# A change to a kernel

A Trainium2 kernel in Tile. Each change is traced through the code before it is run; then its result is given, and at the end why.

## The inputs

From the reference program:

~~~python
D_MODEL = 1024
BATCH = 1
SEQ = 1024
DEPTH = 1
GRID_W = 64
Q_BLOCK = 128
ROPE_THETA = 10000.0
EPS = 1e-6
H_A = 8
QK_NOPE = 64
QK_ROPE = 32
V_DIM_A = 64
Q_LORA = 256
KV_LORA = 128
H_B = 8
KV_B = 2
HD_B = 64
D_FF = 4 * D_MODEL
PLE_DIM = 256
IN_SPLITS = [Q_LORA, KV_LORA + QK_ROPE, H_B * HD_B, KV_B * HD_B, KV_B * HD_B, D_MODEL, D_MODEL]
D_IN = sum(IN_SPLITS)
kernel_name = "hybrid_mla_axial_gqa_gated_block"
_drawn_inputs = setup_inputs
def setup_inputs(seed: int = 0) -> dict:
    key = jax.random.key(seed)
    ks = jax.random.split(key, 24)
    f32 = jnp.float32
    def w(k, shape, fan_in):
        return jax.random.normal(k, shape, f32) * (fan_in ** -0.5)
    def gain(k, shape):
        return 1.0 + 0.05 * jax.random.normal(k, shape, f32)
    L = DEPTH
    return {
        "x": jax.random.normal(ks[0], (BATCH, SEQ, D_MODEL), f32),
        "p": jax.random.normal(ks[1], (DEPTH, BATCH, SEQ, PLE_DIM), f32),
        "g_mix": gain(ks[2], (L, D_MODEL)),
        "w_in": w(ks[3], (L, D_MODEL, D_IN), D_MODEL),
        "g_qa": gain(ks[4], (L, Q_LORA)),
        "w_qb": w(ks[5], (L, Q_LORA, H_A * (QK_NOPE + QK_ROPE)), Q_LORA),
        "g_kva": gain(ks[6], (L, KV_LORA)),
        "w_kvb": w(ks[7], (L, KV_LORA, H_A * (QK_NOPE + V_DIM_A)), KV_LORA),
        "g_qn": gain(ks[8], (L, HD_B)),
        "g_kn": gain(ks[9], (L, HD_B)),
        "w_oa": w(ks[10], (L, H_A * V_DIM_A, D_MODEL), H_A * V_DIM_A),
        "w_ob": w(ks[11], (L, H_B * HD_B, D_MODEL), H_B * HD_B),
        "w_o": w(ks[12], (L, D_MODEL, D_MODEL), D_MODEL),
        "g_mlp": gain(ks[13], (L, D_MODEL)),
        "w_up": w(ks[14], (L, D_MODEL, D_FF), D_MODEL),
        "w_down": w(ks[15], (L, D_FF, D_MODEL), D_FF),
        "g_ple": gain(ks[16], (L, D_MODEL)),
        "w_ple_gate": w(ks[17], (L, D_MODEL, D_MODEL), D_MODEL),
        "w_ple": w(ks[18], (L, PLE_DIM, D_MODEL), PLE_DIM),
        "g_final": gain(ks[19], (D_MODEL,)),
    }
def setup_inputs(seed=0):
    import zlib
    import numpy as np
    out = dict(_drawn_inputs(seed))
    spreads = {}
    factors = {'g_mix': 8.0,
     'g_qa': 8.0,
     'g_kva': 8.0,
     'g_qn': 8.0,
     'g_kn': 8.0,
     'g_ple': 200.0,
     'g_mlp': 5.852,
     'p': 3.418,
     'w_ple_gate': 4.874,
     'w_ple': 3.408}
    for name, (base, spread) in spreads.items():
        noise = np.random.default_rng([zlib.crc32(name.encode()), seed]).standard_normal(out[name].shape)
        drawn = base * np.exp(spread * noise) if base else spread * noise
        out[name] = __import__('jax').numpy.asarray(drawn.astype(out[name].dtype))
    for name, factor in factors.items():
        out[name] = (out[name] * factor).astype(out[name].dtype)
    return out
~~~

## The kernel

This version passes the check below. Parts that the changes do not touch are left out, as marked.

~~~python
from contextlib import ExitStack
import numpy as np
import concourse.bass as bass
from concourse import mybir
from concourse.masks import make_identity
from concourse._compat import with_exitstack
F32 = mybir.dt.float32
F32R = mybir.dt.float32r
BF16 = mybir.dt.bfloat16
F16 = mybir.dt.float16
U32 = mybir.dt.uint32
AF = mybir.ActivationFunctionType
ALU = mybir.AluOpType
AX = mybir.AxisListType
PSUM = bass.MemoryType.PSUM
P = 128
S = 1024
D = 1024
NS = S // P
# ... lines 20 to 43 stand in the diff
LE = [1, 1, 0, 1]
# ... lines 45 to 51 stand in the diff
HA, NOPE, ROPE, DVA = 8, 64, 32, 64
QKA = NOPE + ROPE
QL, KVL = 256, 128
HB, KVB, HDB = 8, 2, 64
DFF = 4096
PLE = 256
C_KV = QL
C_QB = QL + KVL + ROPE
C_KB = C_QB + HB * HDB
C_GATE = C_KB + 2 * KVB * HDB
SCALE_A = -float(QKA) ** -0.5
SCALE_B = -float(HDB) ** -0.5
@with_exitstack
def hybrid_block_kernel(ctx: ExitStack, tc, x, p, g_mix, w_in, g_qa, w_qb, g_kva, w_kvb, g_qn, g_kn,
                        w_oa, w_ob, w_o, g_mlp, w_up, w_down, g_ple, w_ple_gate, w_ple, g_final,
# ... lines 67 to 70 left out
    w_in, w_qb, w_kvb, w_oa, w_ob, w_o = w_in[0], w_qb[0], w_kvb[0], w_oa[0], w_ob[0], w_o[0]
    w_up, w_down, w_ple_gate, w_ple = w_up[0], w_down[0], w_ple_gate[0], w_ple[0]
    cpool = ctx.enter_context(tc.tile_pool(name="cpool", bufs=1))
    wpool = ctx.enter_context(tc.tile_pool(name="wpool", bufs=2))
    bpool = ctx.enter_context(tc.tile_pool(name="bpool", bufs=8))
    tp = ctx.enter_context(tc.tile_pool(name="tp", bufs=2))
    pstack = ctx.enter_context(ExitStack())
    def psum_pools(name, na, nb):
        pstack.close()
        return [pstack.enter_context(tc.tile_pool(name=f"ps{x}{name}", bufs=n, space=PSUM, reuse_waits="tile"))
                for x, n in (("A", na), ("B", nb))]
    psA, psB = psum_pools("z", 2, 4)
    def sub(o, a, b):
        dve.tensor_tensor(o, a, b.bitcast(F32), ALU.subtract)
    def big(name, shape, dt=F32R):
        return bpool.tile(shape, dt, tag="big", name=name)
    def bank(name):
        return psB.tile([P, 512], F32, tag="b1", name=name)
    def bank2(name):
        t = psA.tile([P, 2, 512], F32, tag="b2", name=name)
        return t.rearrange("p a b -> p (a b)")
    def raw_tile(name, shape):
        return wpool.tile(shape, F32, tag="raw", name=f"raw_{name}")
    def load_split(name, src, shape, pool_=None, tag="w", eng=dve):
        q = wpool if pool_ is None else pool_
        raw = raw_tile(name, shape)
        for dst, s in src(raw):
            nc.sync.dma_start(dst, s)
        hi = q.tile(shape, F32R, tag=tag + "H", name=f"hi_{name}")
        act.copy(hi, raw)
        lo = q.tile(shape, F32R, tag=tag + "L", name=f"lo_{name}")
        eng.tensor_tensor(lo, raw, hi.bitcast(F32), ALU.subtract)
        return hi, lo
    def w_tile(name, w, r0, nr, c0, ncol, **kw):
        def src(raw):
            return [(raw, w[r0:r0 + nr * P, c0:c0 + ncol].rearrange("(k p) c -> p k c", p=P))]
        return load_split(name, src, [P, nr, ncol], **kw)
    def mm3(ps, pairs):
        n = len(pairs)
        for i, (ah, al, bh, bl) in enumerate(pairs):
            pe.matmul(ps, ah, bh, start=(i == 0), stop=False)
            pe.matmul(ps, ah, bl, start=False, stop=False)
            pe.matmul(ps, al, bh, start=False, stop=(i == n - 1))
    ident = cpool.tile([P, P], F32, name="ident")
    make_identity(nc, ident)
    mhalf = cpool.tile([P, 8], F32, name="mhalf")
# ... lines 117 to 123 stand in the diff
    kpe_rows = cpool.tile([P, NS, ROPE], F32, name="kpe_rows")
    sums = cpool.tile([P, HA + HB, NS], F32, name="sums")
    gmax = cpool.tile([P, 2], F32, name="gmax")
    back = cpool.tile([P, 6], F32, name="back")
    gates_d = tc.dram_tile([16, P, S], F32, name="gates_d")
    rs_d = tc.dram_tile([8, 2, 2, 512], F32, name="rs_d")
    o_d = tc.dram_tile([4, 2, P, 512], F32, name="o_d")
    vstack = ctx.enter_context(ExitStack())
    vp = vstack.enter_context(tc.tile_pool(name="vp", bufs=1, reuse_waits="tile"))
    Vb = vp.tile([P, NS, KVB, HDB * 2], F16, name="Vb")
    zstack = ctx.enter_context(ExitStack())
    zp = zstack.enter_context(tc.tile_pool(name="zp", bufs=2, reuse_waits="tile"))
    gqa_b = zp.tile([P, QL], F32, name="gqa_b", bufs=1)
    gkva_b = zp.tile([P, KVL], F32, name="gkva_b", bufs=1)
    gqn_b = zp.tile([P, HDB], F32, name="gqn_b", bufs=1)
    gkn_b = zp.tile([P, HDB], F32, name="gkn_b", bufs=1)
    cosb = zp.tile([P, NS, HDB], F32, name="cosb", bufs=1)
    sinb = zp.tile([P, NS, HDB], F32, name="sinb", bufs=1)
    def gain(q, name, src):
        t = q.tile([P, D], F32, tag="gain", name=name, bufs=1)
# ... lines 144 to 153 left out
        act.activation(scratch, src, AF.Square, accum_out=ssq)
# ... lines 155 to 162 left out
    def norm_cols(name, xn, dh, dl, c0, pair=True):
# ... lines 164 to 172 left out
    def rope_b(name, rows, g, s, nh):
        w = nh * HDB
        r3 = rows.rearrange("p (h c) -> p h c", h=nh)
        sq = zp.tile([P, 512], F32, tag="ra", name=f"sq_{name}", bufs=1)
        act.activation(sq[:, :w], rows, AF.Square)
        ssq = tp.tile([P, 8], F32, tag="hss", name=f"hs_{name}")
        dve.reduce_sum(ssq[:, :nh], sq[:, :w].rearrange("p (h c) -> p h c", h=nh), axis=AX.X)
        r = rstd(name, ssq[:, :nh], nh, HDB)
        dve.tensor_tensor(r3, r3, r[:, :nh].unsqueeze(2).broadcast_to([P, nh, HDB]), ALU.mult)
        dve.tensor_tensor(r3, r3, g.unsqueeze(1).broadcast_to([P, nh, HDB]), ALU.mult)
        t1 = zp.tile([P, 512], F32, tag="rc", name=f"t1_{name}", bufs=1)
        dve.tensor_tensor(t1[:, :w].rearrange("p (h c) -> p h c", h=nh), r3,
                          cosb[:, s].unsqueeze(1).broadcast_to([P, nh, HDB]), ALU.mult)
        t2 = zp.tile([P, 512], F32, tag="rb", name=f"t2_{name}", bufs=1)
        q5 = rows.rearrange("p (h a t c) -> p h a t c", h=nh, a=2, t=2)
        t5 = t2[:, :w].rearrange("p (h a t c) -> p h a t c", h=nh, a=2, t=2)
        sb = sinb[:, s].rearrange("p (a t c) -> p a t c", a=2, t=2)
        for a in range(2):
            dve.tensor_tensor(t5[:, :, a], q5[:, :, a, ::-1, :],
                              sb[:, a].unsqueeze(1).broadcast_to([P, nh, 2, 16]), ALU.mult)
        pool.tensor_tensor(rows, t1[:, :w], t2[:, :w], ALU.add)
    def rope_a(name, dst, src, s, nh):
        t1 = tp.tile([P, 4, 32], F32, tag="rd", name=f"a1_{name}", bufs=1)
        t2 = tp.tile([P, 4, 32], F32, tag="re", name=f"a2_{name}", bufs=1)
        s4 = src.rearrange("p h (t c) -> p h t c", t=2)
        cb = cosa[:, s].unsqueeze(1).broadcast_to([P, nh, 2, 16])
        sb = sina[:, s].unsqueeze(1).broadcast_to([P, nh, 2, 16])
        dve.tensor_tensor(t1[:, :nh].rearrange("p h (t c) -> p h t c", t=2), s4, cb, ALU.mult)
# ... lines 201 to 222 stand in the diff
    hH = [big(f"hH{h}", [P, NK, 512]) for h in range(2)]
    hL = [big(f"hL{h}", [P, NK, 512]) for h in range(2)]
    za = big("za", [P, NS, NA], F32)
    def row_mm(name, s, ws, ncol):
        ps = bank(f"z_{name}_{s}")
        h, sl = s // 4, slice((s % 4) * P, (s % 4 + 1) * P)
        mm3(ps[:, :ncol], [(hH[h][:, k, sl], hL[h][:, k, sl]) + ws(k) for k in range(NK)])
        return ps
    def quad(name, w, c0, **kw):
        t = [w_tile(f"{name}_{j}", w, 4 * P * j, 4, c0, 256, **kw) for j in range(2)]
        return lambda k: (t[k // 4][0][:, k % 4], t[k // 4][1][:, k % 4])
    def chunk_a(s):
        act.copy(za[:, s], row_mm("a", s, lambda k: (aH[:, k], aL[:, k]), NA)[:, :NA])
    gmix_b = None
    for s in range(NS):
        xt = zp.tile([P, D], F32, tag="xs", name=f"x{s}", bufs=3)
        nc.sync.dma_start(xt, x[s * P:(s + 1) * P, :])
        if s == 0:
            gmix_b = gain(zp, "gmix_b", g_mix)
        junk = zp.tile([P, D], BF16, tag="junk", name=f"junk{s}", bufs=1)
        norm_rows(f"mix{s}", xt, xt, junk, gmix_b)
        norm_cols(f"mix{s}", xt, hH[s // 4], hL[s // 4], (s % 4) * P, pair=s > 0)
        for u in range(2 * s, 2 * s + 2) if s < 2 else ():
            ks = slice(2 * u, 2 * u + 2)
            raw = zp.tile([P, 2, NA], F32, tag=("zH", "zL")[u % 2], name=f"raw_a{u}")
            nc.sync.dma_start(raw, w_in[2 * u * P:(2 * u + 2) * P, 0:NA].rearrange("(k p) c -> p k c", p=P))
            act.copy(aH[:, ks], raw)
            (dve if u < 2 else pool).tensor_tensor(aL[:, ks], raw, aH[:, ks].bitcast(F32), ALU.subtract)
        if s > 0:
            chunk_a(s - 1)
    for t, src in ((gqa_b, g_qa), (gkva_b, g_kva), (gqn_b, g_qn), (gkn_b, g_kn)):
        nc.sync.dma_start(t, src.broadcast_to(list(t.shape)))
    for t, src in ((cosa, cos_a), (sina, sin_a), (cosb, cos_b), (sinb, sin_b)):
        nc.sync.dma_start(t, src)
    dve.tensor_scalar(gqn_b, gqn_b, SCALE_B, None, op0=ALU.mult)
# ... lines 258 to 280 stand in the diff
    ckvH, ckvL = ckv[:, 0], ckv[:, 1]
    kb_rows = zp.tile([P, NS, KVB * HDB], F32, tag="gain", name="kb_rows", bufs=1)
    kv_k = ckv[:, 2].rearrange("p (a b) -> p a b", a=4)
    cq = big("cq", [P, 4, S])
    qb_rows = big("qb_rows", [P, NS, HB * HDB], F32)
    def lat_rows(s):
        rope_a(f"kpe{s}", kpe_rows[:, s:s + 1], za[:, s, C_KV + KVL:NA].unsqueeze(1), s, 1)
        for nm, c0, w, g in (("cq", 0, QL, gqa_b), ("ck", C_KV, KVL, gkva_b)):
            v = za[:, s, c0:c0 + w]
            junk = zp.tile([P, D], BF16, tag="junk", name=f"junk{nm}{s}", bufs=1)
            r = row_rstd(f"{nm}{s}", v, junk[:, :w], w)
            dve.scalar_tensor_tensor(v, v, r[:, 0:1], g, op0=ALU.mult, op1=ALU.mult)
    def lat_cols(s):
        pt = bank(f"ct{s}")
        for k in range(3):
            pe.transpose(pt[:, k * P:(k + 1) * P], za[:, s, k * P:(k + 1) * P], ident)
        v = pt[:, :256].rearrange("p (k s) -> p k s", k=2)
        sl = slice(s * P, (s + 1) * P)
        act.copy(cq[:, 0:2, sl], v)
# ... lines 300 to 321 stand in the diff
        for i in range(4):
            pe.transpose(pt[:, i * P:(i + 1) * P], kb_rows[:, 4 * h + i], ident)
        sl = slice(512 * h, 512 * (h + 1))
        for v in range(KVB):
            a, b = slice(64 * v, 64 * v + 64), slice(64 - 64 * v, 128 - 64 * v)
            act.copy(Kb[a, 2 * v, sl], pt[a])
            act.copy(Kb[b, 2 * v, sl], pt[a])
            sub(Kb[a, 2 * v + 1, sl], pt[a], Kb[a, 2 * v, sl])
            sub(Kb[b, 2 * v + 1, sl], pt[a], Kb[a, 2 * v, sl])
    qa_rows, Va, kvw = [None, None], [None, None], [None, None]
    qbw = [None, None]
    def prep_qa(g, s, **kw):
        if s == 0:
            qa_rows[g] = big(f"qa_rows{g}", [P, NS, 4, QKA], F32)
            qbw[g] = w_tile(f"qb_{g}", w_qb, 0, 2, 384 * g, 384, **kw)
        wh, wl = qbw[g]
        ps = bank(f"qa{g}_{s}")
        sl = slice(s * P, (s + 1) * P)
        mm3(ps[:, :384], [(cq[:, k, sl], cq[:, 2 + k, sl], wh[:, k], wl[:, k]) for k in range(2)])
        yield
# ... lines 342 to 366 stand in the diff
        sl = slice(s * P, (s + 1) * P)
        mm3(v, [(ckvH[:, sl], ckvL[:, sl], vh, vl)])
        yield
        act.copy(Va[g][:, s, :, 0:64], v)
        dve.tensor_tensor(Va[g][:, s, :, 64:128], v, Va[g][:, s, :, 0:64], ALU.subtract)
    def gate(d, h, q, tag, bufs):
        wh, wl = w_tile(f"g{d}_{h}", w_in, 0, NK, C_GATE + d * P, P)
        ps = bank(f"gt{d}_{h}")
        mm3(ps, [(wh[:, k], wl[:, k], hH[h][:, k], hL[h][:, k]) for k in range(NK)])
# ... lines 376 to 393 stand in the diff
    QT = KT = None
    with tc.tile_pool(name="ap", bufs=2, reuse_waits="tile") as ap:
        def prep_qb(j, h):
            pt = bank(f"qbt{j}_{h}")
            for i in range(4):
                pe.transpose(pt[:, i * P:(i + 1) * P], qb_rows[:, 4 * h + i, 128 * j:128 * (j + 1)], ident)
            yield
            sl = slice(512 * h, 512 * (h + 1))
            for v in range(2):
                a, b = slice(64 * v, 64 * v + 64), slice(64 - 64 * v, 128 - 64 * v)
                slot = 2 * (j % 2) + v
                act.copy(QT[a, slot, sl], pt[a])
                sub(QT[b, slot, sl], pt[a], QT[a, slot, sl])
        def prep_kpe(h):
            nonlocal KT
            if h == 0:
                KT = big("KT", [P, 4, S])
            pt = bank(f"kpt{h}")
            for i in range(4):
                pe.transpose(pt[:ROPE, i * P:(i + 1) * P], kpe_rows[:, 4 * h + i], ident)
            yield
            sl = slice(512 * h, 512 * (h + 1))
            kp = ap.tile([ROPE, 512], F32R, tag="ot", name=f"kp{h}", bufs=OT)
            act.copy(kp, pt[:ROPE])
            for j in range(2):
                act.copy(KT[NOPE:QKA, 2 * j, sl], pt[:ROPE])
                sub(KT[NOPE:QKA, 2 * j + 1, sl], pt[:ROPE], kp)
        def prep_qT(hd, h):
            w = 2 * (hd % 2)
            sl = slice(512 * h, 512 * (h + 1))
            pt = bank(f"qat{hd}_{h}")
            for i in range(4):
                pe.transpose(pt[:QKA, i * P:(i + 1) * P], qa_rows[hd // 4][:, 4 * h + i, hd % 4], ident)
            yield
            act.mul(QT[:QKA, w, sl], pt[:QKA], SCALE_A)
# ... lines 429 to 442 stand in the diff
                if hd < HB:
                    q = QT[:, 2 * ((hd // 2) % 2) + hd % 2, sl]
                    kv = hd // (HB // KVB)
                    pe.matmul(ps[:, ks], q, Kb[:, 2 * kv, ks], start=True, stop=False)
                    pe.matmul(ps[:, ks], q, Kb[:, 2 * kv + 1, ks], start=False, stop=True)
                else:
                    w = 2 * (hd % 2)
                    mm3(ps[:, ks], [(QT[:QKA, w, sl], QT[:QKA, w + 1, sl], KT[:QKA, w, ks], KT[:QKA, w + 1, ks])])
        def values(hd, kt):
            if hd < HB:
                return Vb[:, kt, hd // (HB // KVB)]
            return Va[(hd - HB) // 4][:, kt, (hd - HB) % 4]
        def softmax_tile(g, i):
            hd, qt = g // 2, 4 * (g % 2) + i
            ps = bank2(f"s{hd}_{qt}")
            scores(hd, ps, slice(qt * P, (qt + 1) * P))
            mx = ap.tile([P, 1], F32, tag="mx", name=f"mx{hd}_{qt}", bufs=4)
            e = ap.tile([P, S], F32, tag="P", name=f"p{hd}_{qt}", bufs=EB)
# ... lines 461 to 470 left out
            yield
            hl = ap.tile([P, 2, S], F16, tag="hl", name=f"hl{hd}_{qt}", bufs=HB_)
            if SPLIT:
                act.copy(hl[:, 0, :HX], e[:, :HX])
                dve.tensor_copy(hl[:, 0, HX:], e[:, HX:])
                pool.tensor_tensor(hl[:, 1, :LX], e[:, :LX], hl[:, 0, :LX], ALU.subtract)
                dve.tensor_tensor(hl[:, 1, LX:], e[:, LX:], hl[:, 0, LX:], ALU.subtract)
            else:
                if HE[(4 * g + i) % len(HE)]:
                    act.copy(hl[:, 0], e)
                else:
                    dve.tensor_copy(hl[:, 0], e)
                (pool if LE[(4 * g + i) % len(LE)] else dve).tensor_tensor(hl[:, 1], e, hl[:, 0], ALU.subtract)
            yield
            unit = 2 * g + i // 2
            while unit >= used[0] + NPT:
                yield
            filled.append(4 * g + i)
# ... lines 489 to 496 stand in the diff
            pe.transpose(pt[:8, :P], rs, ident)
            rt = ap.tile([8, P], F32, tag="rt", name=f"rt{e}_{h}", bufs=1)
            act.copy(rt, pt[:8, :P])
            nc.sync.dma_start(rs_d[e, h].rearrange("a (b c) -> (a b) c", c=P), rt)
        osp = [None, None]
        o_pair = {}
        def split_o(e, h):
            n, i = e // 4, e % 4
            if osp[n] is None:
                osp[n] = (big(f"oH{n}", [P, 4, S]), big(f"oL{n}", [P, 4, S]))
            sl = slice(512 * h, 512 * (h + 1))
            if e < 4:
                o = ap.tile([P, 512], F32, tag="oa", bufs=OA, name=f"oa{e}_{h}")
                nc.sync.dma_start(o, o_d[e, h])
            else:
                o = o_pair[e][:, sl]
            bc = ap.tile([P, 512], F32, tag="oa", name=f"bc{e}_{h}", bufs=OA)
            nc.sync.dma_start(bc, rs_d[e, h].unsqueeze(1).broadcast_to([2, 64, 512]))
            (dve if e == 7 else pool).tensor_tensor(o, o, bc, ALU.mult)
            yield
            oh, ol = osp[n]
            u = back[:, e // 2:e // 2 + 1] if e < 4 else back[:, e - 2:e - 1]
            act.mul(oh[:, i, sl], o, u)
            dve.scalar_tensor_tensor(ol[:, i, sl], o, u, oh[:, i, sl].bitcast(F32), op0=ALU.mult, op1=ALU.subtract)
        def finish_group(g, half, av):
            hd, h = g // 2, g % 2
            e = hd // 2
            yield
            t = ap.tile([P, 256], F32, tag="ot", name=f"ot_{g}_{half}", bufs=OT)
            if e not in o_pair:
                o_pair[e] = wpool.tile([P, S], F32, tag=("wH", "wL")[e % 2], name=f"o{e}")
# ... lines 528 to 554 stand in the diff
            next(task)
            later.append(task)
        def settle():
            new = []
            for t in later[::-1] if REV else later:
                if next(t, True) is not True:
                    new.append(t)
            later[:] = new[::-1] if REV else new
        def step(n):
            if n < 4 * NG:
# ... lines 565 to 584 stand in the diff
            hd = g // 2
            av = None
            nf = len(fill[g])
            for t in range(2 * NS):
                half, kt = t // NS, t % NS
                if kt == 0:
                    av = psV.tile([P, 256], F32, tag="av", name=f"av{g}_{half}") if AVB else bank(f"av{g}_{half}")
                old, later[:] = list(later), []
                if not STF:
                    later[:] = old
                    settle()
# ... lines 596 to 607 stand in the diff
                    pe.matmul(av[:, :256], values(hd, kt), PT[(2 * g + half) % NPT][:, n, kt],
                              start=(kt + n == 0), stop=(kt + n == NS))
                if kt == NS - 1:
                    used[0] += 1
# ... lines 612 to 656 stand in the diff
        gmlp_b = gain(op, "gmlp_b", g_mlp)
        for h in range(2):
            for n in range(4):
                cs = slice(256 * n, 256 * (n + 1))
                ws = quad(f"wo{h}_{n}", w_o, 256 * n, **({"pool_": op, "tag": "z"} if n % 2 else {}))
                for s in range(4):
                    xr = op.tile([P, 256], F32, tag="xr", name=f"xr{h}_{n}_{s}", bufs=4)
                    r0 = (4 * h + s) * P
                    nc.sync.dma_start(xr, x[r0:r0 + P, cs])
                    ps = bank(f"wo{h}_{n}_{s}")
                    sl = slice(s * P, (s + 1) * P)
                    mm3(ps[:, :256], [(mH[h][:, k, sl], mL[h][:, k, sl]) + ws(k) for k in range(NK)])
                    dve.tensor_tensor(X[h][:, s, cs], ps[:, :256], xr, ALU.add)
            h2H.append(big(f"h2H{h}", [P, NK, 512]))
            h2L.append(big(f"h2L{h}", [P, NK, 512]))
            for s in range(4):
                xn = op.tile([P, D], F32, tag="xn", name=f"xn2_{h}_{s}")
                norm_rows(f"mlp{h}_{s}", X[h][:, s], xn, xn, gmlp_b)
                norm_cols(f"mlp{h}_{s}", xn, h2H[h], h2L[h], s * P)
    qp = ctx.enter_context(tc.tile_pool(name="qp", bufs=1, reuse_waits="tile"))
    epw = ctx.enter_context(tc.tile_pool(name="epw", bufs=2, reuse_waits="tile"))
# ... lines 678 to 680 left out
    with tc.tile_pool(name="fp", bufs=2, reuse_waits="tile") as fp:
        for b in range(NB):
            u2 = big(f"u2_{b}", [P, 2, 2, S])
            wu = [w_tile(f"up{2 * b + j}", w_up, 0, NK, (2 * b + j) * P, P) for j in range(2)]
            for h, j in ((0, 0), (0, 1), (1, 0), (1, 1)) if b == 0 else ((0, 0), (1, 0), (0, 1), (1, 1)):
                f = 2 * b + j
                wh, wl = wu[j]
# ... lines 688 to 731 left out
    ep = ctx.enter_context(tc.tile_pool(name="ep", bufs=2, reuse_waits="tile"))
    fss = epw.tile([P, NS, 4], F32, name="fss", bufs=1)
    gfin_b = gain(ep, "gfin_b", g_final.unsqueeze(0))
    for h in range(2):
        for n in range(4):
# ... lines 737 to 739 left out
            for s in range(4):
                sl = slice(s * P, (s + 1) * P)
                st = slice((4 * h + s) * P, (4 * h + s + 1) * P)
                pp = bank(f"pp{h}_{n}_{s}")
# ... lines 744 to 782 left out
def kernel(**inputs):
# ... lines 784 to 790 left out
    for name, a in src.items():
        arrays[f"in_{name}_dram"] = a
        args.append(nc.dram_tensor(f"in_{name}_dram", a.shape, mybir.dt.from_np(a.dtype), kind="ExternalInput").ap())
    for i, (shape, dtype) in enumerate(_OUTS):
        dt = mybir.dt.from_np(np.dtype(dtype))
        args.append(nc.dram_tensor(f"out_{i}_dram", shape, dt, kind="ExternalOutput").ap())
# ... lines 797 to 800 left out
~~~

## The check

Each version is built for the chip and then run in the instruction-level simulator with its race detector on. The run must end, and the outputs must be finite and agree with the reference within bounds. A version can fail by a data race, a semaphore race, a deadlock, NaN or inf, wrong values, a read of memory that it has not written, or a refusal by the build. The simulator fills memory that was never written with NaN and refuses most reads of bytes that still belong to an earlier tile. Tile gives a tile its slot at its first write; tiles of one tag take their slots in the order in which the code first writes them, while other ready work may be reordered; a deadlock over slots is found when the kernel is built. The race detector takes semaphore waits and drains, with what follows from them, as order. Queue order serves between TensorE's matmuls and transposes, except in the row-tile case below; on another engine it does not order a compute instruction's write after an earlier compute instruction's read, whatever the distance. It also counts as data races, when nothing orders them, two engines on one PSUM bank and 32-partition quadrant, reads included; two matmuls from different row tiles of one tiling mode into one bank and quadrant; and two Pool instructions in which different Q7 cores both read or both write the same 16 partitions, the cores being counted from each operand's start partition. A wait on an engine's compute instruction covers its earlier compute instructions. Most reads of SBUF or PSUM bytes last written under another tensor's name are refused, padding included.

## Change 1, to the kernel above

~~~diff
--- before.py
+++ after.py
@@ -20,24 +20,24 @@
 NK = D // P
 GRID_W = 64
 THETA = 10000.0
-SPR = 0
+SPR = 48
 LATE = 2
 EB = 3
 HB_ = 4
 NPT = 3
-REV = 1
+REV = 0
 STF = 1
 SA = 2
 AVB = 0
 OA = 2
-SPL = [19, 20, 21, 22, 23, 24, 25, 26, 27, 27, 28, 28, 29, 30]
+SPL = [19, 20, 21, 22, 23, 24, 25, 26, 27, 27, 28, 28, 29, 30, 31]
 MA = 1
-Q0 = 4
+Q0 = 0
 SPLIT = 1
 HX = 384
 LX = 896
 GL = 2
-G0 = 1
+G0 = 5
 QB = 4
 TD = [3]
 HE = [1, 0, 1, 0]
@@ -45,7 +45,17 @@
 OT = 2
 MP = 2
 MY = 1
-SOFF = 3
+TL = {(28, 0): [0], (29, 0): [1], (29, 8): [0], (30, 0): [0], (30, 8): [1], (31, 0): [1], (31, 8): [2], (32, 0): [2, 2]}
+MA = 2
+AD = 0
+KA = 4
+QS = [0,1,2,3,4,5,6,7]
+T8 = 8
+GP = {0: [13], 2: [14], 4: [15]}
+VS = [8, 11, 12]
+KD = 2
+KW = 2
+SOFF = 5
 SP = [0, 4]
 EPS = 1e-6
 PEAK = 15 * float(np.log(2))
@@ -117,7 +127,7 @@
     pool.memset(mhalf, -0.5)
     peak = cpool.tile([P, 1], F32, name="peak")
     pool.memset(peak, PEAK)
-    phalf = cpool.tile([P, 1], F32, name="phalf")
+    phalf = cpool.tile([P, 4], F32, name="phalf")
     pool.memset(phalf, 0.5)
     cosa = cpool.tile([P, NS, 2, 16], F32, name="cosa")
     sina = cpool.tile([P, NS, 2, 16], F32, name="sina")
@@ -201,22 +211,26 @@
         dve.tensor_tensor(t2[:, :nh].rearrange("p h (t c) -> p h t c", t=2), s4[:, :, ::-1, :], sb, ALU.mult)
         pool.tensor_tensor(dst, t1[:, :nh], t2[:, :nh], ALU.add)
     def value_scale(name, cols, unit, n, dst):
-        m = len(cols)
+        m, nk = len(cols), len(cols[0])
         ps = bank2(f"vs_{name}")
-        for k, c in enumerate(cols):
+        for k, c in enumerate(sum(cols, [])):
             pe.transpose(ps[:, k * P:(k + 1) * P], c, ident)
-        q = tp.tile([P, 4], F32, tag="vq", name=f"vq_{name}")
-        act.activation(ps[:, :m * P], ps[:, :m * P], AF.Square, accum_out=q[:, 0:1])
-        dve.tensor_tensor(q[:, 0:1], q[:, 0:1], gmax[:, unit:unit + 1], ALU.mult)
-        dve.tensor_scalar(q[:, 0:1], q[:, 0:1], float(n), 1e-30, op0=ALU.mult, op1=ALU.max)
-        pool.tensor_tensor(q[:, 1:2], q[:, 0:1], phalf, ALU.pow)
-        dve.tensor_scalar(q[:, 2:3].bitcast(U32), q[:, 1:2].bitcast(U32), 0x7f800000, None, op0=ALU.bitwise_and)
-        dve.tensor_scalar(dst, q[:, 2:3], 2.0 ** -14, None, op0=ALU.mult)
-        dve.tensor_scalar(q[:, 3:4], q[:, 2:3], 2.0 ** -14, None, op0=ALU.mult)
-        dve.reciprocal(q[:, 0:1], q[:, 3:4])
-        row = bank(f"vr_{name}")[:, :P]
-        pe.transpose(row, q[:, 0:1].broadcast_to([P, P]), ident)
-        return row
+        q = tp.tile([P, 4, 4], F32, tag="vq", name=f"vq_{name}", bufs=1)
+        a, b, c, d = (q[:, i, :m] for i in range(4))
+        for g in range(m):
+            v = ps[:, g * nk * P:(g + 1) * nk * P]
+            act.activation(v, v, AF.Square, accum_out=a[:, g:g + 1])
+        dve.tensor_scalar(a, a, gmax[:, unit:unit + 1], float(n), op0=ALU.mult, op1=ALU.mult)
+        dve.tensor_scalar(a, a, 1e-30, None, op0=ALU.max)
+        pool.tensor_tensor(b, a, phalf[:, :m], ALU.pow)
+        dve.tensor_scalar(c.bitcast(U32), b.bitcast(U32), 0x7f800000, None, op0=ALU.bitwise_and)
+        dve.tensor_scalar(dst, c, 2.0 ** -14, None, op0=ALU.mult)
+        dve.reciprocal(d, dst)
+        yield
+        rows = bank(f"vr_{name}")
+        for g in range(m):
+            pe.transpose(rows[:, g * P:(g + 1) * P], d[:, g:g + 1].broadcast_to([P, P]), ident)
+        yield rows[:, :m * P]
     NA = QL + KVL + ROPE
     aH = big("aH", [P, NK, NA])
     aL = big("aL", [P, NK, NA])
@@ -258,23 +272,12 @@
     for i, g in enumerate((gmix_b, gkva_b)):
         dve.tensor_reduce(gmax[:, i:i + 1], g, axis=AX.X, op=ALU.max, apply_absolute_value=True)
     dve.tensor_tensor(gmax, gmax, gmax, ALU.mult)
+    wq = quad("qb0", w_in, C_QB, pool_=zp, tag="z", eng=pool)
     raws = [raw_tile(f"k_{j}", [P, 4, 256]) for j in range(2)]
     for j in range(2):
         nc.sync.dma_start(raws[j], w_in[4 * P * j:4 * P * (j + 1), C_KB:C_KB + 256].rearrange("(k p) c -> p k c", p=P))
     chunk_a(NS - 1)
-    vrow = value_scale("b", [raws[k // 4][:, k % 4, P:2 * P] for k in range(NK)], 0, D, back[:, 0:1])
-    act.copy(back[64:128, 1:2], back[64:128, 0:1])
-    act.copy(back[0:64, 1:2], back[64:128, 0:1])
-    act.copy(back[64:128, 0:1], back[0:64, 0:1])
     wkt = []
-    for j in range(2):
-        v = raws[j][:, :, P:2 * P]
-        dve.tensor_tensor(v, v, vrow.unsqueeze(1).broadcast_to([P, 4, P]), ALU.mult)
-        hi = wpool.tile([P, 4, 256], F32R, tag="wH", name=f"hi_k{j}")
-        act.copy(hi, raws[j])
-        lo = wpool.tile([P, 4, 256], F32R, tag="wL", name=f"lo_k{j}")
-        pool.tensor_tensor(lo, raws[j], hi.bitcast(F32), ALU.subtract)
-        wkt.append((hi, lo))
     def wk(k):
         return wkt[k // 4][0][:, k % 4], wkt[k // 4][1][:, k % 4]
     ckv = big("ckv", [P, 3, S])
@@ -300,22 +303,42 @@
         act.copy(ckvH[:, sl], pt[:, 256:384])
         sub(cq[:, 2:4, sl], v, cq[:, 0:2, sl])
         sub(ckvL[:, sl], pt[:, 256:384], ckvH[:, sl])
+    def k_weights():
+        scale = value_scale("b", [[raws[k // 4][:, k % 4, P:2 * P] for k in range(NK)]], 0, D, back[:, 0:1])
+        next(scale)
+        act.copy(back[64:128, 1:2], back[64:128, 0:1])
+        act.copy(back[0:64, 1:2], back[64:128, 0:1])
+        act.copy(back[64:128, 0:1], back[0:64, 0:1])
+        yield
+        vrow = next(scale)
+        for j in range(2):
+            v = raws[j][:, :, P:2 * P]
+            dve.tensor_tensor(v, v, vrow.unsqueeze(1).broadcast_to([P, 4, P]), ALU.mult)
+            hi = wpool.tile([P, 4, 256], F32R, tag="wH", name=f"hi_k{j}")
+            act.copy(hi, raws[j])
+            lo = wpool.tile([P, 4, 256], F32R, tag="wL", name=f"lo_k{j}")
+            pool.tensor_tensor(lo, raws[j], hi.bitcast(F32), ALU.subtract)
+            wkt.append((hi, lo))
+        yield
+    def q_rows(j, s):
+        act.copy(qb_rows[:, s, 256 * j:256 * (j + 1)], row_mm(f"qb{j}", s, wq, 256)[:, :256])
+    kw = k_weights()
+    for s in range(NS):
+        q_rows(0, s)
+        lat_rows(s)
+        if s in (KW, KW + KD):
+            next(kw)
+    wq = quad("qb1", w_in, C_QB + 256, pool_=zp, tag="z", eng=pool)
     for s in range(NS):
         ps = row_mm("k", s, wk, 256)
         act.copy(kb_rows[:, s], ps[:, 0:128])
         v = ps[:, 128:256].rearrange("p (v c) -> p v c", v=KVB)
         act.copy(Vb[:, s, :, 0:64], v)
         dve.tensor_tensor(Vb[:, s, :, 64:128], v, Vb[:, s, :, 0:64], ALU.subtract)
-        lat_rows(s)
-    for j in range(2):
-        kw = {"pool_": zp, "tag": "z", "eng": pool} if j == 0 else {"eng": pool}
-        wq = quad(f"qb{j}", w_in, C_QB + 256 * j, **kw)
-        for s in range(NS):
-            act.copy(qb_rows[:, s, 256 * j:256 * (j + 1)], row_mm(f"qb{j}", s, wq, 256)[:, :256])
-            if j == 0:
-                lat_cols(s)
-            else:
-                rope_b(f"kb{s}", kb_rows[:, s], gkn_b, s, KVB)
+        lat_cols(s)
+    for s in range(NS):
+        q_rows(1, s)
+        rope_b(f"kb{s}", kb_rows[:, s], gkn_b, s, KVB)
     Kb = big("Kb", [P, 4, S])
     def prep_kb(h):
         pt = bank(f"kbt{h}")
@@ -342,25 +365,29 @@
         v = ps[:, :384].rearrange("p (h c) -> p h c", h=4)
         act.copy(qa_rows[g][:, s, :, 0:NOPE], v[:, :, 0:NOPE])
         rope_a(f"qa{g}_{s}", qa_rows[g][:, s, :, NOPE:QKA], v[:, :, NOPE:QKA], s, 4)
-    def prep_va(g, s):
-        if s == 0:
-            if g == 0:
-                both = big("Va", [P, 2, NS, 4, 128], F16)
-                Va[:] = [both[:, i] for i in range(2)]
-            raw = raw_tile(f"kvb_{g}", [P, 2, 4, 64])
-            kv4 = w_kvb[:, 512 * g:512 * (g + 1)].rearrange("p (h t c) -> p t h c", h=4, t=2)
-            for t in range(2):
-                nc.sync.dma_start(raw[:, t], kv4[:, t])
-            for i in range(2):
-                v = raw[:, 1, 2 * i:2 * i + 2]
-                row = value_scale(f"a{g}{i}", [v.rearrange("p h c -> p (h c)")], 1, KVL, back[:, 2 + 2 * g + i:3 + 2 * g + i])
-                dve.tensor_tensor(v, v, row.rearrange("p (h c) -> p h c", h=2), ALU.mult)
+    def kvb_weights():
+        raw = zp.tile([P, 2, HA, 64], F32, tag="gain", name="raw_kvb", bufs=1)
+        kv4 = w_kvb.rearrange("p (h t c) -> p t h c", h=HA, t=2)
+        for t in range(2):
+            nc.sync.dma_start(raw[:, t], kv4[:, t])
+        yield
+        flat = raw[:, 1].rearrange("p h c -> p (h c)")
+        scale = value_scale("a", [[flat[:, P * i:P * (i + 1)]] for i in range(4)], 1, KVL, back[:, 2:6])
+        next(scale)
+        yield
+        dve.tensor_tensor(flat, flat, next(scale), ALU.mult)
+        for g in range(2):
             hi, lo = (zp.tile([P, 4, 64], F32R, tag=t, name=f"{t}_kvb{g}") for t in ("zH", "zL"))
             kh, kl = (kv_k[:, 2 * g + i].rearrange("p (h c) -> p h c", h=4) for i in range(2))
             for a, b, t in ((hi, lo, 1), (kh, kl, 0)):
-                act.copy(a, raw[:, t])
-                sub(b, raw[:, t], a)
+                v = raw[:, t, 4 * g:4 * (g + 1)]
+                act.copy(a, v)
+                sub(b, v, a)
             kvw[g] = [kh, kl, hi, lo]
+        both = big("Va", [P, 2, NS, 4, 128], F16)
+        Va[:] = [both[:, i] for i in range(2)]
+        yield
+    def prep_va(g, s):
         vh, vl = kvw[g][2:]
         ps = bank(f"va{g}_{s}")
         v = ps[:, :256].rearrange("p (h c) -> p h c", h=4)
@@ -376,18 +403,22 @@
         t = q.tile([P, 512], F32, tag=tag, name=f"gst{d}_{h}", bufs=bufs)
         act.activation(t, ps, AF.Sigmoid)
         nc.sync.dma_start(gates_d[d, :, 512 * h:512 * (h + 1)], t)
+    kv = kvb_weights()
     for d in range(16):
         gate(d, 0, zp, "xs", 3)
         if d < NS:
             rope_b(f"qb{d}", qb_rows[:, d], gqn_b, d, HB)
         if d in (3, 4):
             prep_kb(d - 3)
+        if d in VS:
+            next(kv)
     under = [prep_va(g, t) for g in range(2) for t in range(NS)]
-    for d in range(16 - GL):
+    for d in range(16 - sum(map(len, GP.values()))):
         gate(d, 1, zp, "xs", 3)
         for t in [under.pop(0) for _ in range(min(len(under), 2))] if d >= G0 else ():
             next(t)
             next(t, None)
+    assert not under
     zstack.close()
     psA, psB = psum_pools("a", SA, 8 - 2 * SA - AVB)
     psV = pstack.enter_context(tc.tile_pool(name="psV", bufs=AVB, space=PSUM, reuse_waits="tile")) if AVB else psB
@@ -429,14 +460,19 @@
             dve.scalar_tensor_tensor(QT[:QKA, w + 1, sl], pt[:QKA], SCALE_A, QT[:QKA, w, sl].bitcast(F32),
                                      op0=ALU.mult, op1=ALU.subtract)
         def prep_kT(hd, h):
-            w, j = 2 * (hd % 2), hd % 4
-            kh, kl = kvw[hd // 4][:2]
+            j = hd % 4
+            kh, kl = (t[:, j:j + 2].rearrange("p h c -> p (h c)") for t in kvw[hd // 4][:2])
             sl = slice(512 * h, 512 * (h + 1))
             pk = bank(f"kat{hd}_{h}")
-            mm3(pk[:NOPE], [(kh[:, j], kl[:, j], ckvH[:, sl], ckvL[:, sl])])
+            mm3(pk, [(kh, kl, ckvH[:, sl], ckvL[:, sl])])
             yield
-            act.copy(KT[:NOPE, w, sl], pk[:NOPE])
-            sub(KT[:NOPE, w + 1, sl], pk[:NOPE], KT[:NOPE, w, sl])
+            for i in range(2):
+                while done < 8 * (HB + hd + i - 1):
+                    yield
+                assert done <= 8 * (HB + hd + i)
+                v, w = pk[64 * i:64 * i + 64], 2 * i
+                act.copy(KT[:NOPE, w, sl], v)
+                sub(KT[:NOPE, w + 1, sl], v, KT[:NOPE, w, sl])
         def scores(hd, ps, sl):
             for n in range(2):
                 ks = slice(512 * n, 512 * (n + 1))
@@ -489,8 +525,11 @@
             dst = PT[unit % NPT].rearrange("p n k q -> p (n k) q")
             nc.sync.dma_start(dst[:, :, (i % 2) * P:(i % 2 + 1) * P],
                               hl.rearrange("p n k -> p (n k)"), transpose=True)
+            if hd % 2 == 1 and i == 3:
+                yield
+                sum_rows(hd // 2, g % 2)
         used, filled = [0], []
-        def finish_pair(e, h):
+        def sum_rows(e, h):
             rs = ap.tile([P, 8], F32, tag="rs", name=f"rs{e}_{h}", bufs=1)
             dve.reciprocal(rs.rearrange("p (a b) -> p a b", a=2), sums[:, 2 * e:2 * e + 2, 4 * h:4 * h + 4])
             pt = bank(f"rst{e}_{h}")
@@ -528,27 +567,49 @@
             row = 64 * (hd % 2)
             a, b = slice(row, row + 64), slice(64 - row, 128 - row)
             c0 = 512 * h + 256 * half
-            act.copy(t[a], av[b, :256])
-            dve.tensor_tensor(o_pair[e][a, c0:c0 + 256], av[a, :256], t[a], ALU.add)
+            if AD:
+                dve.tensor_tensor(o_pair[e][a, c0:c0 + 256], av[a, :256], av[b, :256], ALU.add)
+            else:
+                act.copy(t[a], av[b, :256])
+                dve.tensor_tensor(o_pair[e][a, c0:c0 + 256], av[a, :256], t[a], ALU.add)
             if hd % 2 == 1 and half == 1:
                 if e < 4:
                     nc.sync.dma_start(o_d[e, h], o_pair[e][:, 512 * h:512 * (h + 1)])
-                finish_pair(e, h)
+        us, ow = {}, {}
+        def mix(d, n):
+            if d % 2 == 0:
+                ow[n] = w_tile(f"ow{d}_{n}", (w_ob, w_oa)[n], 0, 4, d * P, 2 * P)
+            wh, wl = (t[:, :, (d % 2) * P:(d % 2 + 1) * P] for t in ow[n])
+            gg = ap.tile([P, S], F32, tag="hl", name=f"gg{d}_{n}", bufs=HB_)
+            nc.sync.dma_start(gg, gates_d[8 * (1 - n) + d])
+            if n == 0:
+                us[d] = ap.tile([P, 2, 512], F32, tag="P", name=f"u{d}_0", bufs=EB)
+                yield
+                pp = bank2(f"y{d}_0")
+            oh, ol = osp[n]
+            for h in range(2):
+                sl = slice(512 * h, 512 * (h + 1))
+                y = pp[:, sl] if n == 0 else bank(f"y{d}_1_{h}")
+                mm3(y, [(wh[:, e], wl[:, e], oh[:, e, sl], ol[:, e, sl]) for e in range(4)])
+                u = us[d][:, h] if n == 0 else ap.tile([P, 512], F32, tag="oa", name=f"u{d}_1_{h}", bufs=OA)
+                dve.tensor_tensor(u, y, gg[:, sl], ALU.mult)
+                yield u
+        mixes = [mix(d, 0) for d in range(NK)]
+        tail = dict(TL)
         NG = 2 * (HA + HB)
         fill = {g: [] for g in range(NG)}
         for j in range(1, HB // 2):
             fill[max(0, 4 * j - QB)] += [prep_qb(j, h) for h in range(2)]
         fill[11] += [prep_kpe(h) for h in range(2)]
         for hd in range(HA):
-            fill[12 + 2 * hd] += [prep_kT(hd, 0), prep_kT(hd, 1)]
             fill[13 + 2 * hd] += [prep_qT(hd, 0), prep_qT(hd, 1)]
         todo = [prep_qa(1, s) for s in range(NS)]
         for n in range(Q0, NS):
-            fill[(n - Q0) // 3].append(prep_qa(0, n))
-        for g in range(8, NG):
+            fill[QS[n]].append(prep_qa(0, n))
+        for g in range(T8, NG):
             for n in range(min(len(todo), TD[min(g, len(TD) - 1)])):
                 fill[g].append(todo.pop(0))
-        for n in range(14):
+        for n in range(15):
             fill[SPL[n]].append(split_o(n // 2, n % 2))
         later = []
         def begin(task):
@@ -565,20 +626,17 @@
                 begin(softmax_tile(n // 4, n % 4))
         QT = big("QT", [P, 4, S])
         PT = big("PT0", [P, 2, 2, NS, 256], F16)
-        PT = [PT[:, i] for i in range(2)]
-        PT += [ap.tile([P, 2, NS, 256], F16, name=f"PT{i}", bufs=1) for i in range(2, NPT)]
+        PT = [ap.tile([P, 2, NS, 256], F16, name=f"PT{i}", bufs=1) for i in range(2, NPT)] + [PT[:, i] for i in range(2)]
         for h in range(2):
             begin(prep_qb(0, h))
         settle()
-        gate(14, 1, ap, "ot", OT)
-        step(0)
-        step(1)
-        settle()
-        gate(15, 1, ap, "ot", OT)
-        for n in range(2, 4 + SOFF):
-            settle()
+        for n in range(4 + SOFF):
+            for d in GP.get(n, ()):
+                gate(d, 1, ap, "ot", OT)
+            if n > 0:
+                settle()
             step(n)
-            if n - 2 < Q0:
+            if n - 2 in range(Q0):
                 begin(prep_qa(0, n - 2))
         done = 4 + SOFF
         for g in range(NG):
@@ -596,12 +654,18 @@
                 if kt in SP:
                     step(done)
                     done += 1
+                    hd2 = (done + KA) // 8 - HB
+                    if (done + KA) % 16 == 0 and hd2 in range(HA):
+                        for h in range(2):
+                            begin(prep_kT(hd2, h))
                 if STF:
                     new, later[:] = list(later), old
                     settle()
                     later.extend(new)
                 while len(fill[g]) > nf * (2 * NS - 1 - t) // (2 * NS):
                     begin(fill[g].pop(0))
+                for d in tail.get((g, t), ()):
+                    next(mixes[d])
                 if kt == 0:
                     assert all(2 * (2 * g + half) + i in filled for i in range(2))
                 for n in range(2):
@@ -612,45 +676,24 @@
                     begin(finish_group(g, half, av))
         while later:
             settle()
-        for h in range(2):
-            begin(split_o(7, h))
+        begin(split_o(7, 1))
+        for d in tail.get((NG, 0), ()):
+            next(mixes[d])
         settle()
-    vstack.close()
-    psA, psB = psum_pools("m", 2, 4)
-    mH = [None, None]
-    mL = [None, None]
-    with tc.tile_pool(name="mp", bufs=3, reuse_waits="tile") as mp:
-        for h in range(2):
-            mH[h] = big(f"mH{h}", [P, NK, 512])
-            mL[h] = big(f"mL{h}", [P, NK, 512])
-        us = {}
-        def mix(d, n):
-            wh, wl = w_tile(f"ow{d}_{n}", (w_ob, w_oa)[n], 0, 4, d * P, P, pool_=mp, tag="ow")
-            gg = mp.tile([P, S], F32, tag="gg", name=f"gg{d}_{n}", bufs=4)
-            nc.sync.dma_start(gg, gates_d[8 * (1 - n) + d])
-            if n == 0:
-                pp = bank2(f"y{d}_{n}")
-                ys = [pp[:, 0:512], pp[:, 512:1024]]
-            else:
-                ys = [bank(f"y{d}_{n}_{h}") for h in range(2)]
-            oh, ol = osp[n]
-            for h in range(2):
-                sl = slice(512 * h, 512 * (h + 1))
-                mm3(ys[h], [(wh[:, e], wl[:, e], oh[:, e, sl], ol[:, e, sl]) for e in range(4)])
-                u = mp.tile([P, 512], F32, tag=f"u{n}", name=f"u{d}_{n}_{h}", bufs=2 * MA + 2 if n == 0 else 2)
-                dve.tensor_tensor(u, ys[h], gg[:, sl], ALU.mult)
-                us[d, n, h] = u
+        mH = [big(f"mH{h}", [P, NK, 512]) for h in range(2)]
+        mL = [big(f"mL{h}", [P, NK, 512]) for h in range(2)]
         for i in range(NK + MA):
             if i < NK:
-                mix(i, 0)
+                for _ in mixes[i]:
+                    pass
             d = i - MA
             if d >= 0:
-                mix(d, 1)
-                for h in range(2):
-                    u = us[d, 0, h]
-                    pool.tensor_tensor(u, u, us[d, 1, h], ALU.add)
+                u0 = us[d]
+                for h, u in enumerate(mix(d, 1)):
+                    pool.tensor_tensor(u, u, u0[:, h], ALU.add)
                     act.copy(mH[h][:, d], u)
                     sub(mL[h][:, d], u, mH[h][:, d])
+    vstack.close()
     X = [big(f"X{h}", [P, 4, D], F32) for h in range(2)]
     h2H, h2L = [], []
     with tc.tile_pool(name="op", bufs=2, reuse_waits="tile") as op:
~~~

### Trace

1. Hunks in order.
- Constants: REV 0, G0 5, Q0 0, SOFF 5, MA 2, KA 4, KW 2, KD 2, VS, GP, TL. SPL gains 31.
- `phalf` widens to [P,4].
- `value_scale` becomes a generator over m groups; tag "vq" is [P,4,4] with bufs=1; `rows` is a "b1" bank.
- `quad("qb0")` moves before `raws` (tags raw, zH, zL); the k scaling moves into `k_weights` (wH, wL).
- Loops reordered: q_rows(0), then k, then q_rows(1).
- `kvb_weights`: `raw_kvb` on tag "gain" (bufs=1), hi/lo on zH/zL, `Va` on "big".
- Gate loop h=1 runs 13 trips; gate 13 moves into `ap`, where 14 and 15 already stood.
- `prep_kT` computes two heads per bank and waits on `done`.
- `sum_rows` is called from `softmax_tile`.
- `mix` moves into `ap` (tags hl, P, oa, wH, wL, raw, b2, b1); `mp` is removed; `vstack.close()` comes later.

2. Tags raw, zH, zL. "raw" has 2 slots: qb0_0, qb0_1, k_0, k_1, qb1_0, qb1_1.
- qb0's raws are freed by their splits, which need zH/zL. Those slots held `raw_a` u=0..3, freed in the x loop.
- k_j is freed at s=4 (KW+KD), where `k_weights` writes hi_k/lo_k.
- hi_qb1 takes zH slots freed by q_rows(0,7), which precedes it. No cycle.

3. `value_scale("b")`. m=1, nk=8: eight transposes fill 1024 columns of `bank2`; `a[:,0:1]` comes from accum_out. `dve.reciprocal(d, dst)` reads back[:,0:1], and `act.copy(back[64:128,0:1], ...)` overwrites it later; Tile tracks that write-after-read. `row_mm("k")` reads `wkt` only after the loop that fills it. `rows` is read within the same `next(kw)`, so its bank returns at once.

4. `kvb_weights`. `raw_kvb` is 2·8·64·4 = 4096 bytes, equal to the gain slot. The slot held `kb_rows`, last read by prep_kb(1) at d=4; the DMA comes at d=8. At d=11, m=4, nk=1: 512 columns, `a` [P,4], back[:,2:6]. At d=12, `flat` [P,512] meets `rows[:, :512]`. With heads 2i and 2i+1 in block i, the scale lands in back column 2+i, matching `back[:, e-2]` for e=4..7. zH receives two tiles, g=0 and 1, in slots that qb1 released.

5. `under`. 16 tasks, two per trip for d=5..12: 8·2 = 16, so `assert not under` holds. Gates at h=1 cover d 0..12 here and 13..15 through GP.

6. `prep_kT` timing. It begins when (done+4)%16 = 0 and hd2 = (done+4)//8−8 is in 0..7: done 60, 76, 92, 108 give hd2 0, 2, 4, 6.
- `done` starts at 9 and gains 4 per g, so done=60 falls at g=12, t=8; `KT` exists from fill[11].
- hd2=0, i=0 needs done ≥ 56: settled in the same trip, 60 ≤ 64.
- i=1 needs done ≥ 64, reached at g=13, t=8; 64 ≤ 72.
- For hd2=2, i=0 needs done ≥ 72: head 8's tiles are steps 64..71, all issued. i=1 needs done ≥ 80: head 9's steps 72..79, all issued.
- j=2 gives `t[:, 2:4]`, 128 stationary columns, in range.

7. Do "b1" slots run out? `psB` has 8−2·2−0 = 4. Both `pk` banks stay live from done=60 until done=64, leaving two.
- g=12, t=8: av12_1 is allocated, av12_0's finish_group settles, then both pk are written.
- g=13, t=0: av13_0 is allocated while av12_1 waits one settle. Live: pk0, pk1, av12_1, av13_0.
- fill[13] holds prep_qa(1,7)? `todo` has 8 tasks at 3 per g from g=8, so it ends at g=10. fill[13] is two prep_qT; the first begins when 2 > 2·(15−t)//16, at t=0, after `settle` issued av12_1's evacuation.
- `bank` is called for av13_0 first, but its first write, the matmul, follows prep_qT's transposes. So qat takes av12_1's slot, or the fourth, and av13_0 the other. Four live.
- qat is read at t=1. The second prep_qT begins when 1 > 2·(15−t)//16, at t=8; pk is read in that trip's settle, before it.
- A step at t=0 of g=13 may run `sum_rows` only for odd hd: step 61 belongs to group 15, i=1; i=3 is step 63, issued at t=8, with `rst` several settles later. The slots suffice.

8. "big", 8 slots, in attention: cq, ckv, qb_rows, Kb, Va, QT, PT0, plus qa_rows0 at fill[0]: eight, hH/hL having ended with gate 15.
- At entry, hH0/hL0, aH/aL and za are gone; hH1/hL1 live until gate 15 (n=4). cq, ckv, qb_rows, Kb, Va, hH1, hL1, QT make eight.
- PT0 is now index 1 and 2 of `PT`. Unit 0 writes the `ap` tile; unit 1 begins at step 2, and its transpose comes after several yields, later than gate(15) at n=4. Even if issued earlier, it is a DMA waiting on hH1. Gate 15's `raw` load is on the same SP queue; tile 2 begins at n=2 and has at least two yields, resumed at n=3 and n=4, where gates precede `settle`. The load is ahead.
- g=8 writes qa_rows1. Live: cq, ckv, Kb, Va, QT, PT0, qa_rows0, and qb_rows until prep_qb(3) in fill[8]. fill[8] lists prep_qb first, so the slot frees in time.
- KT at g=11 takes cq's slot, last read in g=10. oH0/oL0 at g=19: Kb and qa_rows... Kb ended at g≈14, giving one slot. Live: ckv, Va, QT, PT0, qa_rows0, qa_rows1, KT, oH0 make eight. oL0 needs qa_rows0, last read by prep_qT(3) in fill[19], listed before split_o. It frees.
- oH1/oL1 at g=27: ckv ends at done=108 (g=24); qa_rows1 ends with prep_qT(7) in fill[27], again first.

9. `mix` on wH/wL. `o_pair` e=4,6 sit on wH, e=5,7 on wL, two slots each.
- g=28: ow0_0 hi needs wH. o4 is read by split n=8,9 (g=27); o6 is live. One slot is free.
- Its lo needs wL. o5 is read by fill[28] (n=10, 11), and o7 is first written by finish_group(30).
- hd=g//2 and e=hd//2, so e=7 starts at g=28: o7 is first written at about g=28, t=9. At t=0 wL holds o5 and takes lo_ow0_0: full.
- o7 takes o5's slot; splits 10 and 11 begin at t=0 and t=8, finishing at t=9 in the same settle. With REV=0, finish_group (begun at t=7) is resumed once at t=8 and writes there, before split 11's second part at t=9.
- At t=8 `settle` resumes finish_group past its only `yield`, so `dve.tensor_tensor(o_pair[7]...)` is issued before split_o(5,1) has begun. That split's pool multiply, `act.mul` and DVE `scalar_tensor_tensor` depend on nothing in o7, and Tile may reorder other ready work. The "oa" tiles and oH1 do not need av28_0. No cycle.

10. ow0_0 stays until mix(1,0) ends. ow2_0 at (31,8) needs wH: o6 is freed by split 13 (g=30). It needs wL, held by lo_ow0_0 and o7. mix(1,0) advances at (29,0), (30,8), (31,0), which issues its h=1 matmuls, so the slot frees.

11. Tag "P", EB=3. us[0] is first written at (29,8), while `e` tiles still rotate: steps end at 127, done=128 at g=29, t=12. Two slots remain for them. us[1] comes at (30,8), us[2] after the loop. In the final loop, i=2 runs mix(0,1) before mixes[3], freeing us[0].
- wH there: ow2_0 lives until i=3, ow0_1 from i=2 until i=3; ow4_0 and ow2_1 at i=4. Two at a time. wL: o7 is released by split_o(7,1) before.
- pp0 holds one "b2" slot from (29,8) to (30,0); `scores` uses the other.

12. Reads. split_o(7,0) at g=31 needs rs_d[7,0] from group 30's tile and o7's h=0 columns from g=30, both issued earlier. gates_d[8..15] at h=1 are written by n=4. mH/mL need four "big" slots: ckv/KT, QT, PT0, Va are finished. SBUF: `mp` is gone, and gg and us match their tag sizes of 4096 bytes. The softmax lines 461 to 470 are left out.

13. Weighing. No fault is certain. The riskiest access is the first write of o7 into o5's wL slot at g=28, t=8, issued ahead of o5's last readers; it closes because split_o(5,1) depends on nothing in o7 and Tile reorders ready work. The four-bank "b1" count is next. The forecast is a pass, with a slot deadlock as the main remaining risk.

Verdict before the run: it passes the check (chance of passing: 62 in 100).

### Result

The version passed the check.

## Why change 1 passed

A near version read memory that it had not written, or went out of bounds:

~~~text
RuntimeError: Attempt to read data for sbuf tensor Va_2222 (id: 333) accessed memory that's potentially conflicting with
  - hL0_112 (line 95, id: 27)
~~~

From that version to this one:

~~~diff
--- before.py
+++ after.py
@@ -26,5 +26,5 @@
 HB_ = 4
 NPT = 3
-REV = 1
+REV = 0
 STF = 1
 SA = 2
@@ -38,5 +38,5 @@
 LX = 896
 GL = 2
-G0 = 6
+G0 = 5
 QB = 4
 TD = [3]
@@ -48,4 +48,5 @@
 TL = {(28, 0): [0], (29, 0): [1], (29, 8): [0], (30, 0): [0], (30, 8): [1], (31, 0): [1], (31, 8): [2], (32, 0): [2, 2]}
 MA = 2
+AD = 0
 KA = 4
 QS = [0,1,2,3,4,5,6,7]
@@ -418,4 +419,5 @@
             next(t)
             next(t, None)
+    assert not under
     zstack.close()
     psA, psB = psum_pools("a", SA, 8 - 2 * SA - AVB)
@@ -566,6 +568,9 @@
             a, b = slice(row, row + 64), slice(64 - row, 128 - row)
             c0 = 512 * h + 256 * half
-            act.copy(t[a], av[b, :256])
-            dve.tensor_tensor(o_pair[e][a, c0:c0 + 256], av[a, :256], t[a], ALU.add)
+            if AD:
+                dve.tensor_tensor(o_pair[e][a, c0:c0 + 256], av[a, :256], av[b, :256], ALU.add)
+            else:
+                act.copy(t[a], av[b, :256])
+                dve.tensor_tensor(o_pair[e][a, c0:c0 + 256], av[a, :256], t[a], ALU.add)
             if hd % 2 == 1 and half == 1:
                 if e < 4:
~~~

The tightest place is the list `under`, 16 `prep_va` generators that hold the only writes to `Va`. They run only when popped: `min(len(under), 2)` per trip, `if d >= G0`. The change shortens the loop to `range(16 - sum(map(len, GP.values())))`, 13 trips. `G0 = 5` gives d = 5..12, 8·2 = 16 pops, with none to spare, and `assert not under` pins the count. The earlier kernel had 14 trips and `G0 = 1`: 13 popping trips for the 8 needed.

The near version had `G0 = 6` and no assert: d = 6..12, 14 pops. `prep_va(1, 6)` and `prep_va(1, 7)` never ran, so `Va[1][:, 6]` and `Va[1][:, 7]` stayed unwritten. `values(hd, kt)` hands those bytes to the `av` matmul for hd ≥ 12. The message names `Va_2222` against `hL0_112`, an earlier tile of tag "big". It names no reader; the likely one is `values(12, 6)` at g = 24.

The count comes from the code. The rule comes from the check and the message: most reads of bytes last written under another tensor's name are refused. On a chip the stale bytes would likely enter heads 12 to 15 as values (not run). The simulator pass settles nothing about the chip.

The trace in hindsight. Step 5 decided it: 8·2 = 16 pops. Step 13 ranked o7's slot riskiest instead.

- Step 6, "settled in the same trip": `settle` runs `old` only, so `prep_kT` begun at t=8 resumes at t=9, `done` still 60.
- Step 7, "finish_group settles, then both pk are written": `begin(prep_kT)` precedes `settle`, so the `pk` matmuls come first.
- Step 9, "first written by finish_group(30)" and "t=9": g=28, t=8, corrected within the step.
- Step 9, "finishing at t=9 in the same settle": only split 11 finishes at t=9; split 10, begun at t=0, finishes at t=1.
- Step 11, "done=128 at g=29, t=12": 12+4·29 = 128 falls at t=8.

Step 8's two yields stand in the printed lines of `softmax_tile`; the left-out lines could only add more. The build settles the slot doubts on wL, "b1" and "big".

To carry over. When a change shortens a loop or delays the trip at which it starts draining a list of deferred generators, multiply the active trips by the pops per trip and compare with the list's length. A generator left in the list leaves its part of the tile unwritten.
